# A change to a kernel

A Trainium2 kernel in raw Bass. Each change is traced through the code before it is run; then its result is given, and at the end why.

## The inputs

From the reference program:

~~~python
D_MODEL = 1024
BATCH = 1
SEQ = 128
DEPTH = 2
DEC_BATCH = 1
DEC_SEQ = 512
PAST_LEN = 128
GRID_W = 64
HEAD_DIM = 64
N_HEADS = 8
N_KV_HEADS = 2
ATTN_WIDTH = N_HEADS * HEAD_DIM
KV_WIDTH = N_KV_HEADS * HEAD_DIM
POOL_WIDTH = D_MODEL - ATTN_WIDTH
POOL_WINDOWS = (2, 4, 8, 16)
N_POOL_GROUPS = 4
POOL_GROUP_DIM = POOL_WIDTH // N_POOL_GROUPS
IN_WIDTH = ATTN_WIDTH + 2 * KV_WIDTH + POOL_WIDTH
D_FF = 2816
CONV_WIDTH = 3
Q_BLOCK = 128
ROPE_THETA = 10000.0
EPS = 1e-6
N_MOD = 6
kernel_name = 'hybrid_attn_pool_diffusion_trunk'
_drawn_inputs = setup_inputs
def setup_inputs(seed: int = 0) -> dict:
    key = jax.random.key(seed)
    ks = jax.random.split(key, 24)
    nrm = jax.random.normal
    f32 = jnp.float32
    d = D_MODEL
    return {
        'x_prompt': nrm(ks[0], (BATCH, SEQ, d), f32),
        'x_sample': nrm(ks[1], (DEC_BATCH, DEC_SEQ, d), f32),
        'cache_k': nrm(ks[2], (DEC_BATCH, DEPTH, PAST_LEN, N_KV_HEADS, HEAD_DIM), f32),
        'cache_v': nrm(ks[3], (DEC_BATCH, DEPTH, PAST_LEN, N_KV_HEADS, HEAD_DIM), f32),
        'c': nrm(ks[4], (DEC_BATCH, d), f32),
        'c_ctx': nrm(ks[5], (d,), f32),
        'w_mod': nrm(ks[6], (DEPTH, d, N_MOD * d), f32) * (0.5 * d ** -0.5),
        'b_mod': nrm(ks[7], (DEPTH, N_MOD * d), f32) * 0.01,
        'norm1_g': 1.0 + 0.05 * nrm(ks[8], (DEPTH, d), f32),
        'w_in': nrm(ks[9], (DEPTH, d, IN_WIDTH), f32) * d ** -0.5,
        'q_norm_g': 1.0 + 0.05 * nrm(ks[10], (DEPTH, HEAD_DIM), f32),
        'k_norm_g': 1.0 + 0.05 * nrm(ks[11], (DEPTH, HEAD_DIM), f32),
        'w_pool': nrm(ks[12], (DEPTH, N_POOL_GROUPS, POOL_GROUP_DIM, POOL_GROUP_DIM), f32) * POOL_GROUP_DIM ** -0.5,
        'pool_scale': 1.0 + 0.05 * nrm(ks[13], (DEPTH, POOL_WIDTH), f32),
        'w_out': nrm(ks[14], (DEPTH, d, d), f32) * d ** -0.5,
        'norm2_g': 1.0 + 0.05 * nrm(ks[15], (DEPTH, d), f32),
        'w_up': nrm(ks[16], (DEPTH, d, 2 * D_FF), f32) * d ** -0.5,
        'conv_w': nrm(ks[17], (DEPTH, CONV_WIDTH, 2 * D_FF), f32) * CONV_WIDTH ** -0.5,
        'conv_b': nrm(ks[18], (DEPTH, 2 * D_FF), f32) * 0.01,
        'w_down': nrm(ks[19], (DEPTH, D_FF, d), f32) * D_FF ** -0.5,
        'final_norm_g': 1.0 + 0.05 * nrm(ks[20], (d,), f32),
    }
def setup_inputs(seed=0):
    import zlib
    import numpy as np
    out = dict(_drawn_inputs(seed))
    spreads = {}
    factors = {'cache_k': 8.0,
     'cache_v': 6.665,
     'b_mod': 3.696,
     'q_norm_g': 8.0,
     'pool_scale': 3.926,
     'conv_b': 8.0}
    for name, (base, spread) in spreads.items():
        noise = np.random.default_rng([zlib.crc32(name.encode()), seed]).standard_normal(out[name].shape)
        drawn = base * np.exp(spread * noise) if base else spread * noise
        out[name] = __import__('jax').numpy.asarray(drawn.astype(out[name].dtype))
    for name, factor in factors.items():
        out[name] = (out[name] * factor).astype(out[name].dtype)
    return out
~~~

## The kernel

This version passes the check below. Parts that the changes do not touch are left out, as marked.

~~~python
from contextlib import ExitStack
import numpy as np
import concourse.bass as bass
from concourse import mybir
F32 = mybir.dt.float32
F32R = mybir.dt.float32r
ALU = mybir.AluOpType
ACT = mybir.ActivationFunctionType
AX_X = mybir.AxisListType.X
P = 128
HALF = P // 2
EPS = 1e-6
# ... lines 13 to 15 left out
PAD = max(WINDOWS) // 2
# ... lines 17 to 19 left out
    ident = np.eye(P, dtype=np.float32)
# ... lines 21 to 39 left out
def build(nc, x_prompt, x_sample, cache_k, cache_v, c, c_ctx, w_mod, b_mod, norm1_g, w_in,
          q_norm_g, k_norm_g, w_pool, pool_scale, w_out, norm2_g, w_up, conv_w, conv_b,
          w_down, final_norm_g, consts, y_prompt, y_sample, new_k, new_v):
    DEPTH, D, IN_WIDTH = w_in.shape
    TP, TS = x_prompt.shape[1], x_sample.shape[1]
    T = TP + TS
    HALF_T = T // 2
    PAST = cache_k.shape[2]
    HD = cache_k.shape[4]
    KV = cache_k.shape[3] * HD
    NPOOL = w_pool.shape[1]
    AW = D - NPOOL * P
    NH = AW // HD
    GRP = NH // cache_k.shape[3]
    FF = w_down.shape[1]
    NK = D // P
    NT = T // P
    NQ = AW // P
    NF = FF // P
    NG = 2
# ... lines 60 to 66 stand in the diff
    PER_LAYER = N_IN + N_OUT + NG * PER_GROUP
    IN_U, IN_K, IN_V, IN_Q = 0, NPOOL, NPOOL + 1, NPOOL + 2
    IN_COLUMN = [AW + 2 * KV + P * g for g in range(NPOOL)] + [AW, AW + KV] + [P * t for t in range(NQ)]
# ... lines 70 to 73 left out
    def tile_out(L):
        return tile_in(L) + N_IN
    def tile_up(L, g):
        return tile_out(L) + N_OUT + g * PER_GROUP
# ... lines 78 to 85 stand in the diff
        def sem(name):
            return ctx.enter_context(nc.semaphore(name))
        x = sb("x", [P, NK, T])
        w_raw = sb("w_raw", [P, 2, FG, P])
# ... lines 90 to 95 left out
        ident, head_ones, ones = (cst[:, i * P:(i + 1) * P] for i in range(3))
# ... lines 97 to 100 left out
        gain = sb("gain", [P, DEPTH, 2, 2, NK])
        cond = sb("cond", [P, 2, NK])
# ... lines 103 to 116 stand in the diff
            in_lo = sb("in_lo", [P, NK, T], F32R, at=inputs)
            with ExitStack() as own:
# ... lines 119 to 137 stand in the diff
                tree = sb("tree", [P, 2, U_W], at=own)
            with ExitStack() as own:
                conv = sb("conv", [P, 2, T], at=own)
# ... lines 141 to 146 left out
        pair = [ctx.enter_context(nc.psum_tensor(f"pair{i}", [P, 2 * 512], F32)) for i in range(4)]
        LIN0 = 512 - HALF_T
        lin = [pair[i][:, LIN0:LIN0 + T] for i in range(4)]
        MODP = 832
        V_BMOD, V_CONVB, V_N1, V_N2, V_PS, V_QG, V_KG = (0, 0), (0, 48), (0, 92), (0, 100), (0, 108), (0, 112), (0, 113)
        V_TAP = ((1, 0), (1, NF * 2), (2, 0))
        V_FIN = (2, 44)
        N_ROWS = (114, 88, 52)
        assert 2 * NF == 44 and NK == 8
        def v(L, place, i, n=1):
# ... lines 157 to 162 left out
        s_raw = [sem(f"w_loaded{i}") for i in range(2)]
# ... lines 164 to 166 left out
        s_mraw = [sem(f"mod_loaded{i}") for i in range(2)]
        s_macc, s_mred, s_mod = sem("mod_accumulated"), sem("mod_reduced"), sem("mod_ready")
        s_xupd, s_sq, s_ss, s_ss0 = sem("x_updated"), sem("squares_ready"), sem("squares_summed"), sem("sum_cleared")
        s_stat, s_sd, s_rstd = sem("stat_done"), sem("std_ready"), sem("rstd_ready")
        s_nt, s_hhi, s_h = sem("normed"), sem("h_hi_ready"), sem("h_ready")
# ... lines 172 to 178 stand in the diff
        s_upad, s_u, s_tree, s_tstep, s_pooled = sem("pads_cleared"), sem("u_ready"), sem("window_sums"), sem("tree_step"), sem("pooled")
# ... lines 180 to 185 stand in the diff
        s_act, s_ahi, s_alo = sem("act_ready"), sem("act_hi_ready"), sem("act_lo_ready")
        s_y, s_yt, s_ye, s_yn = sem("y_gained"), sem("y_transposed"), sem("y_copied"), sem("y_normed")
        block = ctx.enter_context(nc.Block())
        w_in_v = [w_in[L].rearrange("(k p) n -> p k n", p=P) for L in range(DEPTH)]
        w_out_v = [w_out[L].rearrange("(k p) n -> p k n", p=P) for L in range(DEPTH)]
        w_up_v = [w_up[L].rearrange("(k p) n -> p k n", p=P) for L in range(DEPTH)]
# ... lines 192 to 202 stand in the diff
            return L * (1 + NG) * NK
        def upd_down(L, g):
# ... lines 205 to 214 stand in the diff
                if not isinstance(k, int) or unit(C, k) >= 2:
                    sp.wait_ge(s_macc, 2 * k + (2 * unit(C, 0) - 2))
                L, ch = C // N_MOD, C % N_MOD
                sp.dma_start(mod_raw[:, s, :], w_mod[L, ds(k * P, P), ch * D:(ch + 1) * D]).then_inc(s_mraw[s], 16)
            def load_first(k):
                if k >= N_FIRST:
                    sp.wait_ge(s_mfirst, k - N_FIRST + 1)
                sp.dma_start(w_first[:, k % N_FIRST, :], w_mod[0, k * P:(k + 1) * P, 0:2 * D]).then_inc(s_first[k], 16)
# ... lines 223 to 229 stand in the diff
            for src, at, n, t in ((b_mod, 0, 48, 0), (conv_b, 48, 44, 0), (norm1_g, 92, NK, 0), (norm2_g, 100, NK, 0),
                                  (pool_scale, 108, NPOOL, 0)):
                sp.dma_start(rows[at:at + n, :, t, :], src.rearrange("l (r c) -> r l c", c=P)).then_inc(s_rows, 16)
# ... lines 233 to 239 left out
            for L in range(DEPTH):
                sp.dma_start(rows[44:44 + NK, L, 2, :], final_norm_g.rearrange("(r c) -> r c", c=P)).then_inc(s_rows, 16)
            for k in range(4):
                load_first(k)
            sp.dma_start(xin[:, 0, :], x_prompt[0]).then_inc(s_x, 16)
            sp.dma_start(xin[:, 1:NT, :], x_sample[0].rearrange("(t p) d -> p t d", p=P)).then_inc(s_x, 16)
# ... lines 246 to 273 stand in the diff
                def load_up(j, L=L, g=0):
                    for s in range(2):
                        load_w(tile_up(L, g) + 2 * j + s, s,
# ... lines 277 to 290 left out
                for g in range(NG):
                    A, B, C = mlp_chunks(L, g)
# ... lines 293 to 329 left out
        def _(pool):
# ... lines 331 to 347 left out
            for L in range(DEPTH):
# ... lines 349 to 360 left out
                for g in range(NPOOL):
                    pool.wait_ge(s_u, 2 * (L * NPOOL + g + 1))
                    src, lo, hi = u[:, g, :], 0, U_W
                    for r in range(g + 1):
# ... lines 365 to 374 left out
                        src = dst
# ... lines 376 to 380 left out
                for e in range(NE):
# ... lines 382 to 385 left out
                    pool.wait_ge(s_shuf, E + 1)
                    pool.tensor_tensor(rope[:, 1, :], rope[:, 0, :], sin, ALU.mult).then_inc(s_rp, 1)
# ... lines 388 to 393 stand in the diff
                    add_squares(2 * L + 1, base, m)
                for g in range(NG):
# ... lines 396 to 408 left out
                base = (2 * L + 2) * NK
                for m in range(NK):
                    add_squares(2 * L + 2, base, m)
# ... lines 412 to 425 stand in the diff
                act_e.wait_ge(s_xupd, upd)
                if not isinstance(count, int) or count >= 2:
                    act_e.wait_ge(s_ss, count - 1)
                act_e.activation(sq[:, m % 2, :], x[:, m, :], ACT.Square).then_inc(s_sq, 1)
            def norm(i, L, which):
# ... lines 431 to 436 left out
                for k in range(NK):
                    for ci, a, b in SEG:
# ... lines 439 to 444 stand in the diff
                act_e.wait_ge(s_vec_t, L + 2)
                for t in range(3):
                    ins = act_e.activation(vec[:, L, t, 0:N_ROWS[t]], pair[2][:, t * P:t * P + N_ROWS[t]], ACT.Copy)
# ... lines 448 to 458 left out
            for L in range(DEPTH):
# ... lines 460 to 474 left out
                for n in range(N_IN):
# ... lines 476 to 495 left out
                    if n == IN_Q + 1:
# ... lines 497 to 508 stand in the diff
                            for a in (g * HALF, (1 - g) * HALF):
                                act_e.activation(k_hi[a:a + HALF, g, :], keys[g * HALF:(g + 1) * HALF, :],
                                                 ACT.Copy).then_inc(s_ks_hi, 1)
# ... lines 512 to 519 left out
                for g in range(NPOOL):
                    act_e.wait_ge(s_pm, L * NPOOL + g + 1)
                    act_e.activation(in_hi[:, NQ + g, :], lin[g % 2], ACT.Copy,
                                     scale=v(L, V_PS, g)).then_inc(s_phi, 1)
# ... lines 524 to 555 stand in the diff
                    N = out + m
# ... lines 557 to 561 left out
                for g in range(NG):
                    def up_iter(j, nxt, nk, L=L, g=g):
                        n = (L * NG + g) * FG + j
                        base = tile_up(L, g)
                        for s in range(2):
# ... lines 567 to 572 left out
                            act_e.activation(conv[:, s, :], lin[s], ACT.Identity, bias=v(L, V_CONVB, s * NF + g * FG + j),
                                             scale=v(L, V_TAP[1], s * NF + g * FG + j)).then_inc(s_ctr, 1)
# ... lines 575 to 581 stand in the diff
                        act_e.activation(silu_a[:, :], conv[:, 0, :], ACT.Silu).then_inc(s_silu, 1)
                    up_iter(0, tile_up(L, g) + 2, NK)
# ... lines 584 to 586 left out
                    last = g == NG - 1 and L == DEPTH - 1
                    down = tile_down(L, g)
                    for m in range(NK):
# ... lines 590 to 593 left out
                        if g == NG - 1:
                            squares((2 * L + 2) * NK + m, upd_down(L, g) + m + 1, m)
                            if L == DEPTH - 1:
                                if m >= 2:
                                    act_e.wait_ge(s_yt, m - 1)
                                act_e.activation(yf[:, m % 2, :], x[:, m, :], ACT.Copy,
                                                 scale=v(0, V_FIN, m)).then_inc(s_y, 1)
            act_e.wait_ge(s_stat, 2 * DEPTH + 1)
            act_e.activation(rtok[:, :], pair[0][:, 0:NT], ACT.Sqrt, bias=eps[:, :], scale=1.0 / D).then_inc(s_sd, 1)
        @block.vector
        def _(dve):
            def y_copy(m):
# ... lines 606 to 616 stand in the diff
                                  ALU.subtract).then_inc(s_wlo, 1)
            def mod_unit(C, k, s):
                if C is None:
                    return
                half = k // 2 if isinstance(k, int) else (k - s) // 2
                mod_unit_at(C, k, s, half, isinstance(k, int) and k == 0)
# ... lines 623 to 637 left out
            def mod_finish(C):
                if C is None:
                    return
                L, ch = C // N_MOD, C % N_MOD
                if C < 2:
                    dve.wait_ge(s_mfirst, NK)
                else:
                    dve.wait_ge(s_mred, C - 1)
                for ci in range(2):
                    if C < 2:
                        sums = pair[C][:, :].rearrange("p (j i r) -> p i j r", j=NK, i=2)[:, ci, :, 0]
                    else:
                        sums = pair[2][:, MODP + ci * NK:MODP + (ci + 1) * NK]
                    ins = dve.tensor_tensor(mod[:, L, ch, ci, :], sums, v(L, V_BMOD, ch * NK, NK), ALU.add)
                ins.then_inc(s_mod, 1)
                if ch % 3 == 1:
                    dve.wait_ge(s_mod, C + 1)
                    for ci in range(2):
                        ins = dve.scalar_tensor_tensor(out=gain[:, L, ch // 3, ci, :], in0=mod[:, L, ch, ci, :],
                                                       scalar=1.0, in1=v(L, (V_N1, V_N2)[ch // 3], 0, NK),
                                                       op0=ALU.add, op1=ALU.mult)
                    ins.then_inc(s_gain, 1)
# ... lines 660 to 679 left out
            def residual(N, s, L, ch, m):
                dve.wait_ge(s_lin, N + 1)
                for ci, a, b in SEG:
                    ins = dve.scalar_tensor_tensor(out=x[:, m, a:b], in0=lin[s][:, a:b],
# ... lines 684 to 691 stand in the diff
            for L in range(DEPTH):
# ... lines 693 to 723 left out
                def pool_low(g):
                    dve.wait_ge(s_phi, L * NPOOL + g + 1)
# ... lines 726 to 732 stand in the diff
                    if n < NPOOL:
                        if n == 0:
                            dve.wait_ge(s_upad, 3 * (L + 1))
                        dve.tensor_copy(u[:, n, U_P:U_P + TP], lin[n % 2][:, 0:TP]).then_inc(s_u, 1)
                        dve.tensor_copy(u[:, n, U_S:U_S + TS], lin[n % 2][:, TP:T]).then_inc(s_u, 1)
                    lo(N + 2, n % 2, NK)
                    if e_of(n - 1) is not None:
                        q_norm(e_of(n - 1))
# ... lines 741 to 746 stand in the diff
                                own = slice(g * HALF, (g + 1) * HALF)
                                dve.tensor_tensor(k_lo[a:a + HALF, g, :], keys[own, :], k_hi[own, g, :].bitcast(F32),
# ... lines 749 to 789 stand in the diff
                        dve.wait_ge(s_mod, L * N_MOD + 3)
# ... lines 791 to 800 left out
                for g in range(NG):
                    base = tile_up(L, g)
                    A, B, C = mlp_chunks(L, g)
# ... lines 804 to 854 left out
        def _(pe):
# ... lines 856 to 870 left out
            def linear_pair(n, nk, rhs_hi, rhs_lo, wait_k=None, order=None):
                pe.wait_ge(s_wlo, n + 2)
                order = list(order or range(nk))
                for r, k in enumerate(order):
                    if wait_k is not None:
                        wait_k(k)
                    for s in range(2):
                        ins = split_matmul(lin[s], s, k, rhs_hi, rhs_lo, k, r == 0, r == nk - 1)
                        if r == nk - 1:
                            ins.then_inc(s_lin, 1)
# ... lines 881 to 887 stand in the diff
                ins.then_inc(s_stat, 1)
            def mod_reduce(C):
                if C is None:
                    return
                pe.wait_ge(s_macc, 2 * unit(C, NK))
                pe.wait_ge(s_mod, C)
                for r in range(2 * NK):
                    ins = pe.matmul(pair[2][:, MODP + r:MODP + r + P], mod_acc[:, r // NK, (r % NK) * P:(r % NK + 1) * P],
                                    ones, start=True, stop=True)
                ins.then_inc(s_mred, 1)
# ... lines 898 to 951 left out
            for L in range(DEPTH):
                if L == 0:
                    pe.wait_ge(s_mod, 2)
                else:
# ... lines 956 to 961 stand in the diff
                        pe.wait_ge(s_free, L * (N_IN - NPOOL) + n - 1 - IN_K)
                    linear(tile_in(L) + n, n % 2, NK, in_hi, in_lo)
# ... lines 964 to 966 left out
                        q_stat(L * NE + e_of(n - 1))
# ... lines 968 to 978 stand in the diff
                for g in range(NPOOL):
                    pe.wait_ge(s_pooled, L * NPOOL + g + 1)
                    if g < 2:
                        pe.wait_ge(s_free, L * (N_IN - NPOOL) + N_IN - 1 + g - IN_K)
# ... lines 983 to 986 left out
                    cut = HALF_T - TP
                    pe.matmul(d[:, TP:HALF_T], wp[:, g, :], u[:, g, U_S:U_S + cut], start=True, stop=True)
                    pe.matmul(d[:, HALF_T:T], wp[:, g, :], u[:, g, U_S + cut:U_S + TS], start=True,
# ... lines 990 to 997 stand in the diff
                    if i < 2:
# ... lines 999 to 1004 left out
                    for kc, oc, n in runs:
                        for r, kk in enumerate((k_hi, k_lo)):
                            ins = pe.matmul(lin[i % 2][:, oc:oc + n], q_st[:, h, b * P:(b + 1) * P],
                                            kk[:, h // GRP, kc:kc + n], start=r == 0, stop=r == 1)
                    ins.then_inc(s_s, 1)
                def transpose_prob(i):
# ... lines 1011 to 1060 stand in the diff
                        mod_reduce(4)
                stat(2 * L + 1)
                for g in range(NG):
                    base = tile_up(L, g)
                    A, B, C = mlp_chunks(L, g)
# ... lines 1066 to 1128 left out
~~~

## The check

Each version is built for the chip and then run in the instruction-level simulator with its race detector on. The run must end, and the outputs must be finite and agree with the reference within bounds. A version can fail by a data race, a semaphore race, a deadlock, NaN or inf, wrong values, a read of memory that it has not written, or a refusal by the build. The simulator fills memory that was never written with NaN and refuses most reads of bytes that still belong to an earlier tile. The race detector takes semaphore waits and drains, with what follows from them, as order. Queue order serves between TensorE's matmuls and transposes, except in the row-tile case below; on another engine it does not order a compute instruction's write after an earlier compute instruction's read, whatever the distance. It also counts as data races, when nothing orders them, two engines on one PSUM bank and 32-partition quadrant, reads included; two matmuls from different row tiles of one tiling mode into one bank and quadrant; and two Pool instructions in which different Q7 cores both read or both write the same 16 partitions, the cores being counted from each operand's start partition. A wait on an engine's compute instruction covers its earlier compute instructions. Most reads of SBUF or PSUM bytes last written under another tensor's name are refused, padding included.

## Change 1, to the kernel above

~~~diff
--- before.py
+++ after.py
@@ -60,7 +60,7 @@
     FG = NF // NG
     N_MOD = 6
     SCALE = float(HD) ** -0.5
-    assert TP == P and TS % P == 0 and KV == P and PAST == P and NF % NG == 0 and HALF_T % 2 == 0
+    assert TP == P and TS % P == 0 and KV == P and PAST == P and NF % NG == 0 and NQ == GRP and HALF_T % 2 == 0
     SEG = ((0, 0, TP), (1, TP, T))
     N_IN, N_OUT = IN_WIDTH // P, NK
     PER_GROUP = 2 * FG + NK
@@ -78,8 +78,10 @@
     def tile_down(L, g):
         return tile_up(L, g) + 2 * FG
     BLOCKS = [1, 0] + list(range(2, NT))
-    UNITS = [(b, h) for b in BLOCKS for h in range(NH)]
+    UNITS = [(b, t + g * GRP) for b in BLOCKS for t in range(NQ) for g in range(2)]
     NU = len(UNITS)
+    NPAIR = NU // 2
+    NO = NU // 4 * 2
     with ExitStack() as ctx:
         def sb(name, shape, dt=F32, at=ctx):
             return at.enter_context(nc.sbuf_tensor(name, shape, dt))
@@ -103,14 +105,16 @@
         eps = sb("eps", [P, 1])
         wp = sb("wp", [P, NPOOL, P])
         past = sb("past", [P, 2, P])
-        val = sb("val", [P, NT, P])
+        v_hi = sb("v_hi", [P, NT + 1, P], F32R)
+        v_lo = sb("v_lo", [P, NT + 1, P], F32R)
+        v_out = sb("v_out", [P, P])
         k_out = sb("k_out", [P, P])
         sq = sb("sq", [P, 2, T])
-        prob = sq
         ssum = sb("ssum", [P, T])
         rstd = sb("rstd", [P, T])
         v_feat = rstd
-        small = sb("small", [P, 2, 4])
+        prob = [sq[:, 0, :], sq[:, 1, :], rstd[:, :]]
+        small = sb("small", [P, 3, 4])
         rtok = sb("rtok", [P, NT])
         with ExitStack() as inputs:
             in_hi = sb("in_hi", [P, NK, T], F32R, at=inputs)
@@ -119,19 +123,21 @@
                 xin = sb("xin", [P, NT, D], at=own)
                 rows = sb("rows", [P, DEPTH, 3, P], at=own)
                 cond_rows = sb("cond_rows", [2 * NK, P], at=own)
-                N_FIRST = 6
+                N_FIRST = 5
                 w_first = sb("w_first", [P, N_FIRST, 2 * D], at=own)
             with ExitStack() as own:
                 norm_t = sb("norm_t", [P, 2, T], at=own)
             with ExitStack() as own:
                 qk = sb("qk", [P, 3, T], at=own)
-                qk_rstd = sb("qk_rstd", [P, 2, T], at=own)
                 keys = sb("keys", [P, T + PAST], at=own)
                 q_st = sb("q_st", [P, NH, T], F32R, at=own)
                 k_hi = sb("k_hi", [P, KV // HD, T + PAST], F32R, at=own)
                 k_lo = sb("k_lo", [P, KV // HD, T + PAST], F32R, at=own)
                 rope = sb("rope", [P, 2, TS], at=own)
-                prob_t = sb("prob_t", [P, 2, T], at=own)
+                with ExitStack() as later:
+                    p_hi = sb("p_hi", [P, 2, NT, 2 * P], F32R, at=later)
+                    p_lo = sb("p_lo", [P, 2, NT, 2 * P], F32R, at=later)
+                qk_rstd = sb("qk_rstd", [P, 2, T], at=own)
                 U_P, U_S = PAD, TP + 2 * PAD
                 U_W = U_S + TS + PAD
                 u = sb("u", [P, NPOOL, U_W], at=own)
@@ -172,7 +178,7 @@
         s_qsq, s_qst, s_qsd, s_qrs = sem("qk_squared"), sem("qk_stat"), sem("qk_std"), sem("qk_rstd_ready")
         s_qraw, s_qn, s_shuf = sem("qk_copied"), sem("qk_normed"), sem("qk_shuffled")
         s_rp, s_qk = sem("rope_part"), sem("qk_ready")
-        s_vf, s_vt, s_val, s_pkt, s_pk = sem("v_copied"), sem("v_transposed"), sem("values_ready"), sem("past_transposed"), sem("past_key_ready")
+        s_vlo, s_vf, s_vt, s_val, s_pkt, s_pk = sem("v_split"), sem("v_copied"), sem("v_transposed"), sem("values_ready"), sem("past_transposed"), sem("past_key_ready")
         s_kt, s_kout = sem("new_key_transposed"), sem("new_key_copied")
         s_past, s_wp = sem("past_loaded"), sem("w_pool_loaded")
         s_out = sem("outputs_written")
@@ -180,6 +186,7 @@
         s_pm, s_phi, s_plo = sem("pool_mixed"), sem("pool_hi"), sem("pool_lo")
         s_qs_hi, s_qs, s_ks_hi, s_ks = sem("query_hi"), sem("query_split"), sem("key_hi"), sem("keys_split")
         s_first, s_const0 = [sem(f"first_loaded{i}") for i in range(8)], sem("ident_loaded")
+        s_phh, s_phl = sem("prob_high"), sem("prob_split")
         s_s, s_max, s_neg, s_exp, s_rec, s_prob = sem("scores_done"), sem("max_ready"), sem("neg_max_ready"), sem("exp_done"), sem("reciprocal_ready"), sem("prob_ready")
         s_pt, s_pte, s_o, s_ohi, s_olo = sem("prob_transposed"), sem("prob_t_ready"), sem("head_done"), sem("o_hi"), sem("o_lo")
         s_ctr, s_tap, s_silu = sem("conv_centre"), sem("conv_tap"), sem("silu_ready")
@@ -192,11 +199,17 @@
         w_down_v = [w_down[L].rearrange("(k p) n -> p k n", p=P) for L in range(DEPTH)]
         def unit(C, k):
             return (C - 2) * NK + k
+        IN_UNITS = {0: ((2, 4), (2, 5)), 1: ((2, 6), (2, 7)), 3: ((3, 0), (3, 1)), 4: ((3, 2),), 5: ((3, 3),)}
         def mlp_chunks(L, g):
             first = L * N_MOD + 5 + 3 * g
             return [C if C < DEPTH * N_MOD else None for C in range(first, first + 3)]
-        def o_bank(pos):
-            return pair[3][:, (pos % 2) * 512:(pos % 2) * 512 + NQ * P].rearrange("p (t c) -> p t c", t=NQ)
+        def o_part(j):
+            quad, r = j // 2, j % 2
+            b, t0, a = BLOCKS[quad * 4 // NH], quad * 4 % NH // 2, r * HALF
+            src = pair[3][a:a + HALF, (quad % 2) * 512:(quad % 2 + 1) * 512].rearrange("p (t r c) -> p t r c", t=2, r=2)
+            return src[:, :, r, :], (slice(a, a + HALF), slice(t0, t0 + 2), slice(b * P, (b + 1) * P))
+        def raw_count(n):
+            return 16 * sum(3 if N_IN <= i % PER_LAYER < N_IN + N_OUT else 1 for i in range(n % 2, n + 1, 2))
         def e_of(n):
             return E_TILE.index(n) if n in E_TILE else None
         def upd_out(L):
@@ -205,10 +218,10 @@
             return upd_out(L) + (1 + g) * NK
         @block.sync
         def _(sp):
-            def load_w(n, s, src, nk):
+            def load_w(n, s, src, nk, k0=0):
                 if not isinstance(n, int) or n >= 2:
                     sp.wait_ge(s_wlo, n - 1)
-                sp.dma_start(w_raw[:, s, 0:nk, :], src).then_inc(s_raw[s], 16)
+                sp.dma_start(w_raw[:, s, k0:nk, :], src).then_inc(s_raw[s], 16)
             def load_mod(C, k, s):
                 if C is None:
                     return
@@ -223,7 +236,12 @@
             def load_in(L, n):
                 load_w(tile_in(L) + n, n % 2, w_in_v[L][:, :, IN_COLUMN[n]:IN_COLUMN[n] + P], NK)
             def load_out(L, m):
-                load_w(tile_out(L) + m, m % 2, w_out_v[L][:, :, m * P:(m + 1) * P], NK)
+                s, c = m % 2, slice(m * P, (m + 1) * P)
+                load_w(tile_out(L) + m, s, w_out_v[L][:, NQ:NK, c], NK, NQ)
+                for g in range(2):
+                    sp.dma_start(w_raw[g * HALF:(g + 1) * HALF, s, 0:NQ, :],
+                                 w_out[L, g * GRP * HD:(g + 1) * GRP * HD, c].rearrange("(t p) n -> p t n", p=HD))\
+                      .then_inc(s_raw[s], 16)
             sp.dma_start(ident, consts[:, 0:P]).then_inc(s_const0, 16)
             for i, src in enumerate((c_ctx, c.rearrange("a d -> (a d)"))):
                 sp.dma_start(cond_rows[i * NK:(i + 1) * NK, :], src.rearrange("(r c) -> r c", c=P)).then_inc(s_crow, 16)
@@ -246,28 +264,32 @@
             sp.dma_start(cst[:, P:n_const], consts[:, P:n_const]).then_inc(s_const, 16)
             for k in range(4, NK):
                 load_first(k)
-            for n in range(4):
+            for s in range(2):
+                load_mod(2, s, s)
+            for n in range(2):
                 load_in(0, n)
             for s in range(2):
-                load_mod(2, s, s)
+                load_mod(2, 2 + s, s)
+            for n in range(2, 4):
+                load_in(0, n)
+            for s in range(2):
+                load_mod(2, 4 + s, s)
             for L in range(DEPTH):
                 if L > 0:
-                    sp.wait_ge(s_o, L * NU)
+                    sp.wait_ge(s_o, L * NPAIR)
                 sp.dma_start(past[:, 0, :], cache_k[0, L].rearrange("t h d -> t (h d)")).then_inc(s_past, 16)
                 sp.dma_start(past[:, 1, :], cache_v[0, L].rearrange("t h d -> t (h d)")).then_inc(s_past, 16)
                 sp.dma_start(wp[:, :, :], w_pool[L].rearrange("g c d -> c g d")).then_inc(s_wp, 16)
-                units_at = {0: (2, 3), 1: (4, 5), 2: (6,), 3: (7,)} if L == 0 else {}
+                units_at = {0: ((2, 6), (2, 7)), 1: ((3, 0), (3, 1)), 3: ((3, 2), (3, 3)), 4: ((3, 4),), 5: ((3, 5),)} if L == 0 else {}
                 for n in range(N_IN):
                     if n + 4 < N_IN:
                         load_in(L, n + 4)
                     else:
                         load_out(L, n + 4 - N_IN)
-                    for k in units_at.get(n, ()):
-                        load_mod(2, k, k % 2)
-                    if L == 0 and n in (4, 5):
-                        load_mod(3, n - 4, n - 4)
+                    for C, k in units_at.get(n, ()):
+                        load_mod(C, k, k % 2)
                 if L == 0:
-                    for k in range(2, NK):
+                    for k in range(6, NK):
                         load_mod(3, k, k % 2)
                     for s in range(2):
                         load_mod(4, s, s)
@@ -388,6 +410,11 @@
                     pool.tensor_tensor(tgt, tgt, cos, ALU.mult).then_inc(s_rp, 1)
                     pool.wait_ge(s_rp, 2 * E + 2)
                     pool.tensor_tensor(tgt, tgt, rope[:, 1, :], ALU.add).then_inc(s_qk, 1)
+                for i in range(NU):
+                    nkeys = P if UNITS[i][0] == 0 else T
+                    pool.wait_ge(s_rec, L * NU + i + 1)
+                    pool.tensor_tensor(prob[i % 3][:, 0:nkeys], prob[i % 3][:, 0:nkeys],
+                                       small[:, i % 3, 2:3].to_broadcast([P, nkeys]), ALU.mult).then_inc(s_prob, 1)
                 clear_sum(2 * L + 1)
                 base = (2 * L + 1) * NK
                 for m in range(NK):
@@ -412,14 +439,12 @@
         @block.scalar
         def _(act_e):
             def hi(n, s, nk):
-                act_e.wait_ge(s_raw[s], 16 * slot_loads(n, s))
-                if not isinstance(n, int) or n >= 2:
+                act_e.wait_ge(s_raw[s], raw_count(n))
+                if n >= 2:
                     act_e.wait_ge(s_lin, n - 1)
                 act_e.activation(w_hi[:, s, 0:nk, :], w_raw[:, s, 0:nk, :], ACT.Copy).then_inc(s_whi, 1)
-            def slot_loads(n, s):
-                return n // 2 + 1 if isinstance(n, int) else (n - s) // 2 + 1
-            def hi_at(base, i, s, nk):
-                act_e.wait_ge(s_raw[s], 16 * (i + (base // 2 + 1)))
+            def hi_at(L, base, i, s, nk):
+                act_e.wait_ge(s_raw[s], 16 * i + (raw_count(tile_up(L, 0)) + 8 * (base - tile_up(L, 0))))
                 act_e.wait_ge(s_lin, 2 * i + (base + s - 1))
                 act_e.activation(w_hi[:, s, 0:nk, :], w_raw[:, s, 0:nk, :], ACT.Copy).then_inc(s_whi, 1)
             def squares(count, upd, m):
@@ -439,6 +464,17 @@
                         act_e.wait_ge(s_nt, 2 * (i * NK + k) + 1 + ci)
                         act_e.activation(in_hi[:, k, a:b], norm_t[:, k % 2, a:b], ACT.Identity,
                                          bias=mod[:, L, 3 * which, ci, k:k + 1]).then_inc(s_hhi, 1)
+            def prob_high(L, i):
+                p, nkt = i // 2, 1 if UNITS[i][0] == 0 else NT
+                if p >= 2:
+                    act_e.wait_ge(s_o, L * NPAIR + p - 1)
+                act_e.activation(p_hi[:, p % 2, 0:nkt, (i % 2) * P:(i % 2 + 1) * P],
+                                 pair[2][:, 0:nkt * P].rearrange("p (t c) -> p t c", t=nkt), ACT.Copy).then_inc(s_phh, 1)
+            def o_high(L, quad):
+                act_e.wait_ge(s_o, L * NPAIR + 2 * quad + 2)
+                for j in (2 * quad, 2 * quad + 1):
+                    src, dst = o_part(j)
+                    act_e.activation(in_hi[dst], src, ACT.Copy).then_inc(s_ohi, 1)
             act_e.wait_ge(s_vec_t, 1)
             act_e.activation(cond[:, :, :].rearrange("p a b -> p (a b)"), pair[2][0:P, 0:2 * NK], ACT.Silu).then_inc(s_cond, 1)
             for L in range(DEPTH):
@@ -497,12 +533,14 @@
                         act_e.wait_ge(s_vt, L + 1)
                         if L > 0:
                             act_e.wait_ge(s_out, 16 * 2 * L)
-                            act_e.wait_ge(s_o, L * NU)
-                        act_e.activation(val[:, :, :], pair[2][:, 0:T].rearrange("p (t c) -> p t c", t=NT),
+                            act_e.wait_ge(s_o, L * NPAIR)
+                        act_e.activation(v_hi[:, 0:NT, :], pair[2][:, 0:T].rearrange("p (t c) -> p t c", t=NT),
                                          ACT.Copy).then_inc(s_val, 1)
+                        act_e.activation(v_hi[:, NT, :], past[:, 1, :], ACT.Copy).then_inc(s_val, 1)
+                        act_e.activation(v_out[:, :], pair[2][:, 0:P], ACT.Copy).then_inc(s_val, 1)
                         act_e.activation(keys[:, TP:TP + PAST], pair[2][:, T:T + P], ACT.Copy).then_inc(s_pk, 1)
-                        act_e.wait_ge(s_val, L + 1)
-                        act_e.dma_start(new_v[0, L].rearrange("t h d -> t (h d)"), val[:, 0, :]).then_inc(s_out, 16)
+                        act_e.wait_ge(s_val, 3 * (L + 1))
+                        act_e.dma_start(new_v[0, L].rearrange("t h d -> t (h d)"), v_out[:, :]).then_inc(s_out, 16)
                         act_e.wait_ge(s_qk, L * NE + 1)
                         act_e.wait_ge(s_pk, L + 1)
                         for g in range(KV // HD):
@@ -524,32 +562,25 @@
                     if g == 1:
                         q_std(NQ)
                 q_hi(3)
-                for i in range(NU + 2):
+                for i in range(NU + 4):
                     if i < NU:
                         un = L * NU + i
-                        b, h = UNITS[i]
-                        nkeys = P if b == 0 else T
+                        nkeys = P if UNITS[i][0] == 0 else T
                         if i == 2:
                             q_hi(NQ)
                         act_e.wait_ge(s_neg, un + 1)
-                        if i >= 2:
-                            act_e.wait_ge(s_pt, un - 1)
-                        act_e.activation(prob[:, i % 2, 0:nkeys], lin[i % 2][:, 0:nkeys], ACT.Exp,
-                                         bias=small[:, i % 2, 0:1], scale=SCALE,
-                                         accum_out=small[:, i % 2, 1:2]).then_inc(s_exp, 1)
-                    if 1 <= i <= NU:
-                        un = L * NU + i - 1
-                        nkeys = P if UNITS[i - 1][0] == 0 else T
-                        act_e.wait_ge(s_pt, un + 1)
-                        if i - 1 >= 2:
-                            act_e.wait_ge(s_o, un - 1)
-                        act_e.activation(prob_t[:, (i - 1) % 2, 0:nkeys], pair[2][:, 0:nkeys],
-                                         ACT.Copy).then_inc(s_pte, 1)
-                    if i >= 2 and (i - 1) % NH == 0:
-                        pos = (i - 1) // NH - 1
-                        b = BLOCKS[pos]
-                        act_e.wait_ge(s_o, L * NU + (pos + 1) * NH)
-                        act_e.activation(in_hi[:, 0:NQ, b * P:(b + 1) * P], o_bank(pos), ACT.Copy).then_inc(s_ohi, 1)
+                        if i >= 3:
+                            act_e.wait_ge(s_pt, un - 2)
+                        elif i == 2:
+                            act_e.wait_ge(s_vt, L + 1)
+                        act_e.activation(prob[i % 3][:, 0:nkeys], lin[i % 2][:, 0:nkeys], ACT.Exp,
+                                         bias=small[:, i % 3, 0:1], scale=SCALE,
+                                         accum_out=small[:, i % 3, 1:2]).then_inc(s_exp, 1)
+                    if 2 <= i < NU + 2:
+                        act_e.wait_ge(s_pt, L * NU + i - 1)
+                        prob_high(L, i - 2)
+                    if i >= 7 and (i - 7) % 4 == 0:
+                        o_high(L, (i - 7) // 4)
                 up = tile_up(L, 0)
                 out = tile_out(L)
                 for m in range(N_OUT):
@@ -575,7 +606,7 @@
                             if isinstance(nxt, int):
                                 hi(nxt + s, s, nk)
                             else:
-                                hi_at(base + 2, j, s, nk)
+                                hi_at(L, base + 2, j, s, nk)
                         act_e.wait_ge(s_tap, 8 * n + 4)
                         if L + g > 0 or not isinstance(j, int) or j > 0:
                             act_e.wait_ge(s_alo, n)
@@ -606,11 +637,17 @@
                 dve.wait_ge(s_yt, m + 1)
                 dve.tensor_copy(yout[:, :, m * P:(m + 1) * P],
                                 pair[2 + m % 2][:, 0:T].rearrange("p (t c) -> p t c", t=NT)).then_inc(s_ye, 1)
-            def o_low(L, pos):
-                b = BLOCKS[pos]
-                dve.wait_ge(s_ohi, L * NT + pos + 1)
-                dve.tensor_tensor(in_lo[:, 0:NQ, b * P:(b + 1) * P], o_bank(pos),
-                                  in_hi[:, 0:NQ, b * P:(b + 1) * P].bitcast(F32), ALU.subtract).then_inc(s_olo, 1)
+            def prob_low(L, i):
+                p, nkt = i // 2, 1 if UNITS[i][0] == 0 else NT
+                dve.wait_ge(s_phh, L * NU + i + 1)
+                c = slice((i % 2) * P, (i % 2 + 1) * P)
+                dve.tensor_tensor(p_lo[:, p % 2, 0:nkt, c], pair[2][:, 0:nkt * P].rearrange("p (t c) -> p t c", t=nkt),
+                                  p_hi[:, p % 2, 0:nkt, c].bitcast(F32), ALU.subtract).then_inc(s_phl, 1)
+            def o_low(L, quad):
+                for j in (2 * quad, 2 * quad + 1):
+                    src, dst = o_part(j)
+                    dve.wait_ge(s_ohi, L * NO + j + 1)
+                    dve.tensor_tensor(in_lo[dst], src, in_hi[dst].bitcast(F32), ALU.subtract).then_inc(s_olo, 1)
             def lo(n, s, nk):
                 dve.wait_ge(s_whi, n + 1)
                 dve.tensor_tensor(w_lo[:, s, 0:nk, :], w_raw[:, s, 0:nk, :], w_hi[:, s, 0:nk, :].bitcast(F32),
@@ -684,8 +721,12 @@
                                                    scalar=mod[:, L, ch, ci, m:m + 1], in1=x[:, m, a:b],
                                                    op0=ALU.mult, op1=ALU.add)
                 ins.then_inc(s_xupd, 1)
+            for k in range(2):
+                mod_unit(2, k, k)
             for n in range(2):
                 lo(n, n, NK)
+            for k in range(2, 4):
+                mod_unit(2, k, k % 2)
             dve.wait_ge(s_vec, 1)
             for C in range(2):
                 mod_finish(C)
@@ -726,7 +767,6 @@
                     dve.scalar_tensor_tensor(out=in_lo[:, NQ + g, :], in0=lin[g % 2], scalar=v(L, V_PS, g),
                                              in1=in_hi[:, NQ + g, :].bitcast(F32), op0=ALU.mult,
                                              op1=ALU.subtract).then_inc(s_plo, 1)
-                units_at = {0: (0, 1), 1: (2, 3), 2: (4,), 3: (5,), 4: (6,), 5: (7,)} if L == 0 else {}
                 for n in range(N_IN):
                     N = tile_in(L) + n
                     dve.wait_ge(s_lin, N + 1)
@@ -741,6 +781,12 @@
                     if 2 <= n < 2 + NPOOL:
                         window_end(n - 2)
                     if n == IN_Q + 1:
+                        dve.wait_ge(s_val, 3 * (L + 1))
+                        dve.wait_ge(s_pk, L + 1)
+                        dve.tensor_tensor(v_lo[:, 0:NT, :], pair[2][:, 0:T].rearrange("p (t c) -> p t c", t=NT),
+                                          v_hi[:, 0:NT, :].bitcast(F32), ALU.subtract).then_inc(s_vlo, 1)
+                        dve.tensor_tensor(v_lo[:, NT, :], past[:, 1, :], v_hi[:, NT, :].bitcast(F32),
+                                          ALU.subtract).then_inc(s_vlo, 1)
                         for g in range(KV // HD):
                             for i, a in enumerate((g * HALF, (1 - g) * HALF)):
                                 dve.wait_ge(s_ks_hi, (L * 2 + g) * 2 + 1)
@@ -749,41 +795,41 @@
                                                   ALU.subtract).then_inc(s_ks, 1)
                     if n in (IN_Q + 2, IN_Q + 3):
                         q_low(n - IN_Q - 1)
-                    for k in units_at.get(n, ()):
-                        mod_unit(2, k, k % 2)
+                    if L == 0 and n == 3:
+                        mod_finish(2)
+                    for C, k in IN_UNITS.get(n, ()) if L == 0 else ():
+                        mod_unit(C, k, k % 2)
                 for g in range(NPOOL):
                     pool_low(g)
                     if g == 1:
                         q_norm(NQ)
                 q_low(3)
-                if L == 0:
-                    mod_finish(2)
-                for i in range(NU + 1):
+                for i in range(NU + 5):
                     if i < NU:
                         un = L * NU + i
                         nkeys = P if UNITS[i][0] == 0 else T
                         dve.wait_ge(s_s, un + 1)
-                        dve.tensor_reduce(small[:, i % 2, 3:4], lin[i % 2][:, 0:nkeys], AX_X, ALU.max).then_inc(s_max, 1)
+                        dve.tensor_reduce(small[:, i % 3, 3:4], lin[i % 2][:, 0:nkeys], AX_X, ALU.max).then_inc(s_max, 1)
                         dve.wait_ge(s_max, un + 1)
-                        if i >= 2:
-                            dve.wait_ge(s_exp, un - 1)
-                        dve.tensor_scalar(small[:, i % 2, 0:1], small[:, i % 2, 3:4], -SCALE, None,
+                        if i >= 3:
+                            dve.wait_ge(s_exp, un - 2)
+                        dve.tensor_scalar(small[:, i % 3, 0:1], small[:, i % 3, 3:4], -SCALE, None,
                                           ALU.mult).then_inc(s_neg, 1)
-                    if i > 0:
+                    if 1 <= i <= NU:
                         un = L * NU + i - 1
-                        nkeys = P if UNITS[i - 1][0] == 0 else T
                         dve.wait_ge(s_exp, un + 1)
-                        dve.reciprocal(small[:, (i - 1) % 2, 2:3], small[:, (i - 1) % 2, 1:2]).then_inc(s_rec, 1)
-                        dve.wait_ge(s_rec, un + 1)
-                        dve.tensor_scalar(prob[:, (i - 1) % 2, 0:nkeys], prob[:, (i - 1) % 2, 0:nkeys],
-                                          small[:, (i - 1) % 2, 2:3], None, ALU.mult).then_inc(s_prob, 1)
+                        if i > 3:
+                            dve.wait_ge(s_prob, un - 2)
+                        dve.reciprocal(small[:, (i - 1) % 3, 2:3], small[:, (i - 1) % 3, 1:2]).then_inc(s_rec, 1)
+                    if 3 <= i < NU + 3:
+                        prob_low(L, i - 3)
                     if i == 2:
                         q_low(NQ)
-                    if i >= 3 and (i - 2) % NH == 0:
-                        o_low(L, (i - 2) // NH - 1)
-                    if L == 0 and i >= 4 and i % 4 == 0 and i < 4 + 4 * NK:
-                        mod_unit(3, i // 4 - 1, (i // 4 - 1) % 2)
-                o_low(L, NT - 1)
+                    if i >= 8 and (i - 8) % 4 == 0:
+                        o_low(L, (i - 8) // 4)
+                    if L == 0 and i in (9, 11, 13, 15):
+                        k = 4 + (i - 9) // 2
+                        mod_unit(3, k, k % 2)
                 for m in range(N_OUT):
                     N = tile_out(L) + m
                     if m == 0:
@@ -881,7 +927,7 @@
             def stat(i):
                 pe.wait_ge(s_ss, (i + 1) * NK)
                 if i % 2 == 1:
-                    pe.wait_ge(s_olo, (i // 2 + 1) * NT)
+                    pe.wait_ge(s_olo, (i // 2 + 1) * NO)
                 for hf in range(2):
                     a = hf * HALF_T
                     ins = pe.matmul(lin[3][:, a:a + HALF_T], ones, ssum[:, a:a + HALF_T], start=True, stop=True)
@@ -956,6 +1002,8 @@
                     pe.wait_ge(s_xupd, upd_down(L - 1, NG - 1) + NK)
                 linear_pair(tile_in(L), NK, in_hi, in_lo, h_wait(2 * L))
                 for n in range(2, N_IN):
+                    if n == 3 and L == 0:
+                        mod_reduce(2)
                     if n - 2 < IN_K:
                         pe.wait_ge(s_u, 2 * (L * NPOOL + n - 1))
                     else:
@@ -968,11 +1016,14 @@
                     if n == IN_Q:
                         pe.wait_ge(s_free, L * (N_IN - NPOOL) + IN_V - IN_K + 1)
                         pe.wait_ge(s_past, 32 * (L + 1))
+                        if L == 0:
+                            pe.wait_ge(s_mod, 3)
                         for b in range(NT):
                             pe.transpose(pair[2][:, b * P:(b + 1) * P], v_feat[:, b * P:(b + 1) * P], ident)
                         pe.transpose(pair[2][:, T:T + P], past[:, 0, :], ident).then_inc(s_vt, 1)
                     if n == IN_Q + 2:
                         pe.wait_ge(s_pk, L + 1)
+                        pe.wait_ge(s_vlo, 2 * L + 1)
                         pe.wait_ge(s_qn, L * NE + 1)
                         pe.transpose(pair[2][:, T:T + P], keys[:, 0:P], ident).then_inc(s_kt, 1)
                 pe.wait_ge(s_wp, 16 * (L + 1))
@@ -990,8 +1041,6 @@
                               stop=True).then_inc(s_pm, 1)
                     if g == 1:
                         q_stat(L * NE + NQ)
-                if L == 0:
-                    mod_reduce(2)
                 def scores(i):
                     b, h = UNITS[i]
                     un = L * NU + i
@@ -1011,50 +1060,50 @@
                     un = L * NU + i
                     pe.wait_ge(s_prob, un + 1)
                     if i > 0:
-                        pe.wait_ge(s_pte, un)
+                        pe.wait_ge(s_phl, un)
                     else:
-                        pe.wait_ge(s_val, L + 1)
+                        pe.wait_ge(s_vlo, 2 * (L + 1))
                         pe.wait_ge(s_kout, L + 1)
                     for kt in range(1 if UNITS[i][0] == 0 else NT):
-                        ins = pe.transpose(pair[2][:, kt * P:(kt + 1) * P], prob[:, i % 2, kt * P:(kt + 1) * P], ident)
+                        ins = pe.transpose(pair[2][:, kt * P:(kt + 1) * P], prob[i % 3][:, kt * P:(kt + 1) * P], ident)
                     ins.then_inc(s_pt, 1)
-                def weigh(i):
-                    b, h = UNITS[i]
-                    pos = i // NH
-                    un = L * NU + i
-                    a = (h % 2) * HALF
-                    g = h // GRP
-                    pe.wait_ge(s_pte, un + 1)
-                    if h == 0:
-                        if pos >= 2:
-                            pe.wait_ge(s_olo, L * NT + pos - 1)
-                        if pos == 0:
+                def weigh(p, part):
+                    b, quad = UNITS[2 * p][0], p // 2
+                    if part == 0:
+                        pe.wait_ge(s_phl, L * NU + 2 * p + 2)
+                        if p % 2 == 0 and quad >= 2:
+                            pe.wait_ge(s_olo, L * NO + 2 * (quad - 1))
+                        if p == 0:
                             pe.wait_ge(s_qsd, (L + 1) * NE)
-                    dst = pair[3][a:a + HALF, (pos % 2) * 512 + h // 2 * P:(pos % 2) * 512 + (h // 2 + 1) * P]
-                    nkt = 1 if b == 0 else NT
-                    for kt in range(nkt):
-                        vv = val[:, 0, g * HD:(g + 1) * HD] if b == 0 else \
-                            past[:, 1, g * HD:(g + 1) * HD] if kt == 0 else val[:, kt, g * HD:(g + 1) * HD]
-                        ins = pe.matmul(dst, vv, prob_t[:, i % 2, kt * P:(kt + 1) * P], start=kt == 0, stop=kt == nkt - 1)
-                    ins.then_inc(s_o, 1)
+                    c = (quad % 2) * 512 + (p % 2) * 2 * P
+                    kts = [(0, 0)] if b == 0 else [(kt, NT if kt == 0 else kt) for kt in range(NT)]
+                    cut = (len(kts) + 1) // 2
+                    for kt, vt in kts[:cut] if part == 0 else kts[cut:]:
+                        for r, (vv, pp) in enumerate(((v_hi, p_hi), (v_lo, p_hi), (v_hi, p_lo))):
+                            last = kt == kts[-1][0] and r == 2
+                            ins = pe.matmul(pair[3][:, c:c + 2 * P],
+                                            vv[:, vt, :],
+                                            pp[:, p % 2, kt, :], start=kt == 0 and r == 0, stop=last)
+                            if last:
+                                ins.then_inc(s_o, 1)
                 scores(0)
                 scores(1)
-                for i in range(NU):
+                for i in range(NU + 4):
                     if i + 2 < NU:
                         scores(i + 2)
-                    if i > 0:
-                        weigh(i - 1)
-                    transpose_prob(i)
-                weigh(NU - 1)
+                    if i >= 3 and (i - 3) // 2 < NPAIR:
+                        weigh((i - 3) // 2, (i - 3) % 2)
+                    if 1 <= i <= NU:
+                        transpose_prob(i - 1)
+                if L == 0:
+                    mod_reduce(3)
                 for i in range(2):
                     pe.wait_ge(s_exp, (L + 1) * NU - 1 + i)
                 def out_wait(k):
                     if k == 0:
-                        pe.wait_ge(s_olo, (L + 1) * NT)
+                        pe.wait_ge(s_olo, (L + 1) * NO)
                 linear_pair(tile_out(L), NK, in_hi, in_lo, out_wait, list(range(NQ, NK)) + list(range(NQ)))
                 for m in range(2, N_OUT):
-                    if m == 2 and L == 0:
-                        mod_reduce(3)
                     pe.wait_ge(s_xupd, upd_out(L) + m - 1)
                     linear(tile_out(L) + m, m % 2, NK, in_hi, in_lo)
                     if m == 5 and L == 0:
~~~

### Trace

**Step 1. The hunks.**
- Asserts and constants: `NQ == GRP`, and `UNITS` in order (block, t, g). NT=5 and NH=8 give NU=40, NPAIR=20, NO=20.
- Buffers: `val` becomes `v_hi`, `v_lo`, `v_out`; `prob` has three slots (two in `sq`, one in `rstd`); `small` has three; `p_hi`/`p_lo` share bytes with `qk_rstd`, `u`, `tree`; N_FIRST is 5.
- Semaphores: `s_vlo`, `s_phh`, `s_phl` are new and `s_pte` loses its use.
- Loads: `load_out` makes three DMAs, with `raw_count`. Modulation units for C=2 and 3 move earlier.
- Pool scales the probabilities. ACT and DVE split them into high and low parts; PE weighs two heads at once into `pair[3]`.
- `mod_reduce(2)` moves to n=3 and `mod_reduce(3)` to after attention.

**Step 2. Space and overlay.** The early region is 20480+3072+512+40960 = 65024 bytes. The attention region is 47616 through `rope`, then the larger of `p_hi`+`p_lo` (20480) and `qk_rstd`+`u`+`tree` (5120+10624+5312 = 21056), so 68672. The old one was 73792. Permanent growth is 3072+3072+512-2560+16 = 4112, less than the 5120 saved here. The MLP region is partly left out, so the full total cannot be formed.

**Step 3. Can `p_hi` overwrite live `u`, `tree` or `qk_rstd`?** The first write is `prob_high(L, 0)` after `s_pt`. That transpose waits `s_prob`, incremented by Pool after its tree work, and Pool waited `s_rec`, which DVE issues after `q_norm(NQ)`. PE's reads of `u` precede the transpose on its queue. `p_lo` follows `s_phh`. In the next layer `u` is copied again from `lin` and `s_upad` counts 3 per layer, so the pads are cleared anew. Pool gets there only after its squares, which rest on `s_xupd` and hence on attention's matmuls. The overlay closes.

**Step 4. `raw_count`.** An even slot in layer 0 gets five input loads, four output tiles of three, then up tiles of one. PER_LAYER is 10+8+2·30 = 78, even, so parity holds across layers. `hi_at` adds `8 * (base - tile_up(L, 0))`: base+2 at g=0 adds 16, and g=1 adds 30·8 = 15 loads more. Odd slots have equal counts. Only the first DMA of an output tile waits on `s_wlo`, and the other two follow it in SP's program. The reader waits for all three completions, as the Trainium skill's DMA page asks: no partial count shows which bytes have landed.

**Step 5. Early modulation units: is `cond` ready?** DVE now runs `mod_unit(2, k, k)` before `s_vec`; the body of `mod_unit_at` is left out. The SP load of unit 0 follows `load_first(7)`, which waits `s_mfirst` ≥ 3. The first-modulation products behind that semaphore need `cond`. So `cond` precedes the mod DMA that DVE waits for.

Later trips: `load_mod(2,4)` needs `s_macc` 6, from unit 2, before the layer loop. At SP n=1, `load_mod(3,0)` needs 14, from (2,6) at DVE n=1, loaded at SP n=0. At n=3, (3,2) needs 18, from (3,0) at DVE n=3. At the end (3,6) needs 26, from (3,4) at DVE i=9, and is used at i=13. No cycle.

**Step 6. `mod_reduce(2)`.** It waits `s_macc` 16, complete at DVE n=1. `mod_finish(2)` comes before unit (3,0) at n=3, so `mod_acc` has been read when C=3 begins. The sums sit in columns 832 on of `pair[2]`, bank 1; the vector transposes shown end in bank 0. The value transposes that write bank 1 wait `s_mod` 3. For C=3, `mod_reduce(3)` waits 32, reached at i=15, and PE has by then waited for the last `s_phl`. Closed.

**Step 7. Values.** ACT writes `v_hi`, `v_out`, then `keys`, all reading `pair[2]`. DVE waits `s_val` 3(L+1) and `s_pk` before reading that PSUM, so no reader pair meets in a bank. The key transpose waits `s_vlo` 2L+1, the PSUM subtraction; attention's first transpose waits both. `past` is reloaded only after `s_o` L·NPAIR, and `v_out` is rewritten only after `s_out`.

**Step 8. Three slots of `prob` and `small`.** Exp of unit i waits `s_pt` un-2, so unit i-3 is transposed, which implies its multiply and reciprocal. The reciprocal waits `s_prob` un-2 before replacing the multiplier Pool reads. The negative maximum waits exp of unit i-3. The max column: DVE's previous iteration waited exp of unit i-2, hence `s_neg` of older units, which orders the write after the old read. Slot 2 is `v_feat`; ACT waits `s_vt` first, and the later `rstd` write follows PE's stat.

**Step 9. Does the pipeline turn?** PE trips: i=1 scores(3), transpose(0); i=2 scores(4), transpose(1), needing `s_phl` 1; i=3 scores(5), weigh(0,0), needing `s_phl` 2. DVE i=3 gives low(0) after ACT i=2, and DVE i=4 gives low(1) after ACT i=3, whose `s_pt` 2 is from PE i=2. DVE i=4 needs scores(4), already issued. Middle: ACT i=7 wants `s_o` 2, from weigh(1,1) at PE i=6; DVE i=8 does `o_low(0)`, having scores(8) from PE i=6. Last: transpose(39) at i=40, weigh(19,1) at i=42, `o_high` quad 9 at ACT i=43, `o_low` at DVE i=44. The ranges 44, 44 and 45 include them. No deadlock from the printed waits.

**Step 10. Reuse of `p_hi` and PSUM.** `prob_high` for pair p waits `s_o` p-1, so pair p-2 has finished. Next transposes wait `s_phl` of the previous unit. Quad q writes bank q%2 of `pair[3]`, after `s_olo` of quad q-2. Can ACT and DVE collide inside a quad? ACT's part 0 reads partitions 0–63 and part 1 reads 64–127; DVE waits `s_ohi` per part. They meet only in different quadrants, which the Trainium skill's PSUM page allows.

The second pair's `start` clears bits for the bank, but the first pair's group has stopped by then, and only bits are cleared, not data. For block 0 the part-1 list is empty and part 0 increments `s_o` once.

**Step 11. Values of the output.** `v_hi[:, vt, :]` puts group g on rows 64g. Column half r holds head t+4r, and `o_part` takes rows 64r with half r. `load_out` places `w_out` rows 256g+64t+p at partition 64g+p, chunk t. These agree. Past values use index NT at kt=0, as keys put past first. The split keeps hi·hi, lo·hi, hi·lo.

**Step 12. Unseen line.** Heads now run 0,4,1,5,2,6,3,7. The query waits of `scores` are left out, so their fit to this order cannot be read. The splits occur in time: q tile 4 at i=2, before scores(5) for head 6 is needed by DVE at i=5.

**Step 13. Weighing.** No printed line yields a fault. The riskiest new access is the reuse of `p_hi`/`p_lo` across pairs and over `u`; it is closed by `act_e.wait_ge(s_o, L * NPAIR + p - 1)` and the `s_prob` chain. What remains is the hidden query wait and the unseen space total. The forecast is a pass.

Verdict before the run: it passes the check (chance of passing: 77 in 100).

### Result

The version passed the check.

## Why change 1 passed

A near version failed with a data race:

~~~text
PsumBankConflict: PSUM bank conflict (core 0): DVE READ(pair2) and the earlier Activation READ(pair2) both use PSUM bank 4, partitions 0-31, and nothing orders them: the earlier instruction is Activation instruction #62 and engine DVE is only synchronized with Activation instructions through #61.
Prior Instruction I-1605 : ACT Activation out=[dt.float32@v_out_set:[[128, 128], [1, 128]]] in=[dt.float32@pair2_set:[[1024, 128], [1, 128]], 0, 1, 0] func=ActivationFunctionType.Copy  update:S[values_ready]++1
[cut]
~~~

From that version to this one:

~~~diff
--- before.py
+++ after.py
@@ -582,5 +582,4 @@
                     if i >= 7 and (i - 7) % 4 == 0:
                         o_high(L, (i - 7) // 4)
-                o_high(L, NU // 4 - 1)
                 up = tile_up(L, 0)
                 out = tile_out(L)
@@ -783,5 +782,6 @@
                         window_end(n - 2)
                     if n == IN_Q + 1:
-                        dve.wait_ge(s_val, 3 * L + 2)
+                        dve.wait_ge(s_val, 3 * (L + 1))
+                        dve.wait_ge(s_pk, L + 1)
                         dve.tensor_tensor(v_lo[:, 0:NT, :], pair[2][:, 0:T].rearrange("p (t c) -> p t c", t=NT),
                                           v_hi[:, 0:NT, :].bitcast(F32), ALU.subtract).then_inc(s_vlo, 1)
@@ -831,5 +831,4 @@
                         k = 4 + (i - 9) // 2
                         mod_unit(3, k, k % 2)
-                o_low(L, NU // 4 - 1)
                 for m in range(N_OUT):
                     N = tile_out(L) + m
@@ -1018,4 +1017,6 @@
                         pe.wait_ge(s_free, L * (N_IN - NPOOL) + IN_V - IN_K + 1)
                         pe.wait_ge(s_past, 32 * (L + 1))
+                        if L == 0:
+                            pe.wait_ge(s_mod, 3)
                         for b in range(NT):
                             pe.transpose(pair[2][:, b * P:(b + 1) * P], v_feat[:, b * P:(b + 1) * P], ident)
@@ -1023,4 +1024,5 @@
                     if n == IN_Q + 2:
                         pe.wait_ge(s_pk, L + 1)
+                        pe.wait_ge(s_vlo, 2 * L + 1)
                         pe.wait_ge(s_qn, L * NE + 1)
                         pe.transpose(pair[2][:, T:T + P], keys[:, 0:P], ident).then_inc(s_kt, 1)
~~~

The easiest place to break is where two engines read the transposed values. On ACT, `v_hi[:, 0:NT, :]`, `v_out` and the past part of `keys` are copied from `pair[2]`. On DVE, `v_lo[:, 0:NT, :]` is the difference of `pair[2][:, 0:T]` and `v_hi`. With T = 640 that read spans the first bank of `pair[2]` and 128 columns of its second.

The data `v_lo[:, 0:NT, :]` needs is ready after the first `s_val` increment, so a smaller count looks enough. The near version waited `3 * L + 2`, which covers the two `v_hi` writes. The third increment belongs to `v_out`, which reads columns 0 to 127 of the first bank. The message names that copy as Activation #62, with DVE synchronized only through #61. The part shown does not print the DVE instruction, likely the first `v_lo` subtraction.

`dve.wait_ge(s_val, 3 * (L + 1))` now covers `v_out`. `dve.wait_ge(s_pk, L + 1)` covers the `keys` copy, whose columns 640 to 767 share the second bank with the end of the DVE read. No run of a version lacking only that second wait is shown.

The deciding rule is in the check and the message: two engines' reads of one PSUM bank and quadrant need order. The Trainium skill's PSUM page agrees and reports collisions for ScalarE reads with VectorE reads.

On a chip. No chip run of this version is shown, and a pass in the simulator leaves that open.

The trace in hindsight. Step 7 decided it: it named the `s_val` 3(L+1) and `s_pk` waits as what keeps the readers of one bank apart. Step 13 ranked the reuse of `p_hi` higher, though the near run failed at the `v_out` copy.

Step 7 has one false phrase, "all reading `pair[2]`": of the four activations three do, while the second `v_hi` write reads `past[:, 1, :]`.

The byte sums, load counts and loop trips of steps 2, 4, 5, 8 and 9 recount correctly. Step 5 on `cond` rested on left-out lines, as did step 3 on the squares. Step 12's query waits and step 2's space total were left open; the pass settles both for the build and the check.

To carry over. When a change adds a PSUM reader on DVE beside ACT copies of the same tensor, set its wait to cover every earlier ACT read of the banks and quadrants it touches, not just the copy that produces its operand.
